# A change to a kernel

A Trainium2 kernel in raw Bass. Each change is traced through the code before it is run; then its result is given, and at the end why.

## The inputs

From the reference program:

~~~python
D_MODEL = 2048
BATCH = 1
SEQ = 256
DEPTH = 1
HEAD_DIM = 128
A_HEADS = 12
DILATED_PATTERNS = ((128, 1), (512, 4), (2048, 16))
B_HEADS = 8
M_HEADS = 4
M_HEAD_DIM = 256
MEM_LEN = 256
A_WIDTH = A_HEADS * HEAD_DIM
B_WIDTH = B_HEADS * HEAD_DIM
M_WIDTH = M_HEADS * M_HEAD_DIM
N_BRANCH = 3
BLK = 128
REL_BUCKETS = 32
REL_MAX_DIST = 2048
EPS = 1e-6
IN_WIDTHS = (A_WIDTH, A_WIDTH, A_WIDTH, A_WIDTH,
             B_WIDTH, B_WIDTH, B_WIDTH, B_WIDTH, B_HEADS,
             M_WIDTH, M_WIDTH, N_BRANCH * D_MODEL)
IN_COLS = 4 * A_WIDTH + 4 * B_WIDTH + B_HEADS + 2 * M_WIDTH + N_BRANCH * D_MODEL
kernel_name = "hybrid_gated_dilated_fox_memory_block"
_drawn_inputs = setup_inputs
def setup_inputs(seed: int = 0) -> dict:
    key = jax.random.key(seed)
    ks = jax.random.split(key, 20)
    f32 = jnp.float32
    def gain(k, shape):
        return 1.0 + 0.02 * jax.random.normal(k, shape, f32)
    return {
        "x": jax.random.normal(ks[0], (BATCH, SEQ, D_MODEL), f32),
        "mem": jax.random.normal(ks[1], (BATCH, MEM_LEN, D_MODEL), f32),
        "norm_g": gain(ks[2], (DEPTH, D_MODEL)),
        "mem_norm_g": gain(ks[3], (DEPTH, D_MODEL)),
        "w_in": jax.random.normal(ks[4], (DEPTH, D_MODEL, IN_COLS), f32) * D_MODEL ** -0.5,
        "b_forget": jnp.linspace(2.0, 6.0, B_HEADS, dtype=f32)[None]
                    + 0.1 * jax.random.normal(ks[5], (DEPTH, B_HEADS), f32),
        "b_gate": 0.02 * jax.random.normal(ks[6], (DEPTH, N_BRANCH, D_MODEL), f32),
        "rel_bias": 0.1 * jax.random.normal(ks[7], (REL_BUCKETS, A_HEADS), f32),
        "q_norm_a": gain(ks[8], (DEPTH, HEAD_DIM)),
        "k_norm_a": gain(ks[9], (DEPTH, HEAD_DIM)),
        "q_norm_b": gain(ks[10], (DEPTH, HEAD_DIM)),
        "k_norm_b": gain(ks[11], (DEPTH, HEAD_DIM)),
        "q_norm_m": gain(ks[12], (DEPTH, M_HEAD_DIM)),
        "k_norm_m": gain(ks[13], (DEPTH, M_HEAD_DIM)),
        "w_mem_kv": jax.random.normal(ks[14], (DEPTH, D_MODEL, 2 * M_WIDTH), f32) * D_MODEL ** -0.5,
        "w_proj_a": jax.random.normal(ks[15], (DEPTH, A_WIDTH, D_MODEL), f32) * A_WIDTH ** -0.5,
        "w_proj_b": jax.random.normal(ks[16], (DEPTH, B_WIDTH, D_MODEL), f32) * B_WIDTH ** -0.5,
        "w_proj_m": jax.random.normal(ks[17], (DEPTH, M_WIDTH, D_MODEL), f32) * M_WIDTH ** -0.5,
        "w_out": jax.random.normal(ks[18], (DEPTH, D_MODEL, D_MODEL), f32) * D_MODEL ** -0.5,
    }
def setup_inputs(seed=0):
    import zlib
    import numpy as np
    out = dict(_drawn_inputs(seed))
    spreads = {}
    factors = {'norm_g': 8.0,
     'mem_norm_g': 8.0,
     'b_gate': 8.0,
     'rel_bias': 8.0,
     'q_norm_a': 8.0,
     'k_norm_a': 8.0,
     'q_norm_b': 8.0,
     'k_norm_b': 8.0,
     'q_norm_m': 8.0,
     'k_norm_m': 8.0}
    for name, (base, spread) in spreads.items():
        noise = np.random.default_rng([zlib.crc32(name.encode()), seed]).standard_normal(out[name].shape)
        drawn = base * np.exp(spread * noise) if base else spread * noise
        out[name] = __import__('jax').numpy.asarray(drawn.astype(out[name].dtype))
    for name, factor in factors.items():
        out[name] = (out[name] * factor).astype(out[name].dtype)
    return out
~~~

## The kernel

This version passes the check below. Parts that the changes do not touch are left out, as marked.

~~~python
import math
import numpy as np
import concourse.bass as bass
from concourse import mybir
from concourse.alu_op_type import AluOpType as ALU
F32 = mybir.dt.float32
F32R = mybir.dt.float32r
ACT = mybir.ActivationFunctionType
AX = mybir.AxisListType
P = 128
D = 2048
S = 256
TT = S // P
KT = D // P
CW = 512
A_HEADS, B_HEADS, M_HEADS, HD, MD = 12, 8, 4, 128, 256
AW, BW, MW = A_HEADS * HD, B_HEADS * HD, M_HEADS * MD
A0 = 0
B0 = 4 * AW
F0 = B0 + 4 * BW
M0 = F0 + B_HEADS
G0 = M0 + 2 * MW
NCOLS = G0 + 3 * D
EPS = 1e-6
MASKED = 1e30
LK = 4
UK = 2
RING = 4
CU = KT // UK
BODY_U = 4 * CU
PROJ_K = (MW // P, AW // P, BW // P)
MERGE_U = 3 * CU + sum(PROJ_K) // UK
M_GROUPS = MW // CW
A_GROUPS = AW // CW
B_GROUPS = BW // CW
AB_GROUPS = A_GROUPS + B_GROUPS
GROUPS = M_GROUPS + AB_GROUPS
NCH = D // CW
OZ_M, OZ_A, OZ_B = 0, PROJ_K[0], PROJ_K[0] + PROJ_K[1]
SEG = 3 * P
S_SCORES = (0, 1)
S_PROBT = (9, 10)
S_PV = 14
S_QT, S_KT = 15, 23
S_OZT = 20
U_Z = (2, 3)
U_LOGITS = (3, 5)
U_PROBS = (4, 6)
U_COPY = (12, 13)
U_OZ = (17, 18)
U_SQ = (10, 18)
U_NORM = (13, 21)
U_EVAC = (18, 26)
U_SPLIT = (23, 24)
U_V = (27, 28)
def last_use(slot, n):
    return max(x for x in range(n) if x % RING == slot)
def x_evac(s):
    return {0: (0,), 1: (1, 2), 2: (3, 4), 3: (5, 6), 4: (7,)}.get(s, ())
def hybrid_block(nc, x, mem, norm_g, mem_norm_g, w_in, b_forget, b_gate, rel_bias,
                 q_norm_a, k_norm_a, q_norm_b, k_norm_b, q_norm_m, k_norm_m,
                 w_mem_kv, w_proj_a, w_proj_b, w_proj_m, w_out, consts, onehot, out):
    def sb(name, shape, dt=F32):
        return nc.alloc_sbuf_tensor(name, shape, dt)
    hT = [sb("hT_hi", [P, KT, S], F32R), sb("hT_lo", [P, KT, S], F32R)]
    mT = [sb("mT_hi", [P, KT, S], F32R), sb("mT_lo", [P, KT, S], F32R)]
    ozT = [sb("ozT_hi", [P, sum(PROJ_K), S], F32R), sb("ozT_lo", [P, sum(PROJ_K), S], F32R)]
    raw = sb("w_raw", [P, RING, LK, CW])
    whi = sb("w_hi", [P, RING, UK, CW], F32R)
    wlo = sb("w_lo", [P, RING, UK, CW], F32R)
    group = sb("group", [P, 8 * 1024])
    def part(at, n):
        return group[:, at:at + n]
    qT = part(0, 1024).rearrange("p (b s) -> p b s", b=4)
    kT = part(1024, 1024).rearrange("p (b s) -> p b s", b=4)
# ... lines 76 to 81 left out
    mem_sb = part(0, 2 * D).rearrange("p (t c) -> p t c", t=TT)
# ... lines 83 to 91 left out
    ident = cst[:, 0:P]
# ... lines 93 to 106 left out
    half = sb("half", [P, 8])
    gx = sb("gx", [P, KT])
# ... lines 109 to 118 left out
    inv = sb("inv", [P, 8])
    spare = sb("spare", [P, 2])
    rden = sb("rden", [P, 8])
    rel_dram = nc.dram_tensor("rel_by_distance", (A_HEADS, SEG), F32, kind="Internal").ap()
    crow_dram = nc.dram_tensor("forget_sums", (B_HEADS, S), F32, kind="Internal").ap()
    bias_dram = nc.dram_tensor("bias_tiles", (AB_GROUPS, P, 4, SEG), F32, kind="Internal").ap()
    acc = [[nc.alloc_psum_tensor(f"acc{c}{t}", [P, CW], F32) for t in range(TT)] for c in range(2)]
    side = [nc.alloc_psum_tensor(f"side{i}", [P, CW], F32) for i in range(4)]
    x_banks = side + acc[1] + side[0:2]
    sem = nc.alloc_semaphore
    load_in = [sem(f"load_in{i}") for i in range(RING)]
    x_in = [sem(f"x_in{i}") for i in range(TT)]
    gx_in, mem_in = sem("gx_in"), sem("mem_in")
    ident_in, cst_in = sem("ident_in"), sem("cst_in")
    small_in, wf_in = sem("small_in"), sem("wf_in")
    hi_done, lo_done, unit_used = sem("hi_done"), sem("lo_done"), sem("unit_used")
    chunk_taken = sem("chunk_taken")
    scores_done, logits_done, probs_done = sem("scores_done"), sem("logits_done"), sem("probs_done")
    probT_done, probT_copied, pv_done = sem("probT_done"), sem("probT_copied"), sem("pv_done")
    inv_done, rden_done, oz_done = sem("inv_done"), sem("rden_done"), sem("oz_done")
    ozT_done, oz_hi, oz_lo = sem("ozT_done"), sem("oz_hi"), sem("oz_lo")
    squares, sums, means, roots = sem("squares"), sem("sums"), sem("means"), sem("roots")
    qkT_done, qkT_evac = sem("qkT_done"), sem("qkT_evac")
    z_tanh, gains_set = sem("z_tanh"), sem("gains_set")
    bias_in, bias_out = sem("bias_in"), sem("bias_out")
    gb_in, gate_tanh = sem("gb_in"), sem("gate_tanh")
    mixed, mergedT_done, m_hi, m_lo = sem("mixed"), sem("mergedT_done"), sem("m_hi"), sem("m_lo")
    res_in, out_sem = sem("res_in"), sem("out_sem")
    pre = {n: sem("pre_" + n) for n in (
# ... lines 148 to 150 left out
    def at(n, k):
        return n + k
    x_v = x.rearrange("b (t p) d -> (b t) p d", p=P)
    mem_v = mem.rearrange("b (t p) d -> (b t) p d", p=P)
# ... lines 155 to 162 left out
    def body_chunks(kind, b):
        if kind == "m":
            return [(w_in_v[:, :, M0:], b * CW), (w_kv_v, b * CW), (w_kv_v[:, :, MW:], b * CW),
                    (w_in_v[:, :, M0 + MW:], b * CW)]
        if kind == "a":
            return [(w_in_v[:, :, A0 + i * AW:], b * CW) for i in range(4)]
        return [(w_in_v[:, :, B0 + i * BW - A_GROUPS * CW:], b * CW) for i in range(4)]
    block = nc.Block()
    with block as block:
        @block.sync
        def _(sp):
            sp.dma_start(ident, consts[:, 0:P]).then_inc(ident_in, 16)
            for t in range(TT):
                sp.dma_start(raw[:, 2 + t].rearrange("p k c -> p (k c)"), x_v[t]).then_inc(x_in[t], 16)
            def load(view, col, k, slot):
                sp.dma_start(raw[:, slot], view[:, k:k + LK, bass.ds(col, CW)]).then_inc(load_in[slot], 16)
            def loads(chunks, u0, before):
                i = 0
                for view, col, tiles in chunks:
                    for k in range(0, tiles, LK):
                        slot = i % RING
                        if i >= RING:
                            sp.wait_ge(lo_done, at(u0, 2 * (i - RING) + 2))
                        elif before is not None:
                            sp.wait_ge(lo_done, at(u0, 2 * (last_use(slot, before) - before) + 2))
                        elif slot >= 2:
                            sp.wait_ge(pre["xT"], 8)
                            sp.wait_ge(pre["sumx"], slot - 1)
                        load(view, col, k, slot)
                        if before is None and i in (1, 3):
                            sp.dma_start(mem_sb[:, i // 2], mem_v[i // 2]).then_inc(mem_in, 16)
                        if before is None and i == 3:
                            sp.dma_start(cst[:, P:], consts[:, P:]).then_inc(cst_in, 16)
                        i += 1
            def body(kind, b, u0, before):
                loads([(w, c, KT) for w, c in body_chunks(kind, b)], u0, before)
            for b in range(M_GROUPS):
                body("m", b, b * BODY_U, None if b == 0 else 2 * CU)
            ab0 = M_GROUPS * BODY_U
            body("a", 0, ab0, 2 * CU)
            with sp.Fori(1, A_GROUPS) as b:
                body("a", b, ab0 + b * BODY_U, 2 * CU)
            with sp.Fori(A_GROUPS, AB_GROUPS) as b:
                body("b", b, ab0 + b * BODY_U, 2 * CU)
            def merge(n, first, u0, before):
                c = (n - first) * CW
                views = [(w_in_v[:, :, G0 + i * D:], KT) for i in (2, 0, 1)]
                views += [(w_pm, PROJ_K[0]), (w_pa, PROJ_K[1]), (w_pb, PROJ_K[2])]
                loads([(w[:, :, first * CW:], c, tiles) for w, tiles in views], u0, before)
            m0 = GROUPS * BODY_U
            merge(0, 0, m0, 2 * CU)
            with sp.Fori(1, NCH) as n:
                merge(n, 1, m0 + n * MERGE_U, MERGE_U // 2)
            loads([(w_o, n * CW, KT) for n in range(NCH)], m0 + NCH * MERGE_U, MERGE_U // 2)
        @block.gpsimd
        def _(pool):
            pool.memset(half[:], -0.5).then_inc(pre["half"], 1)
            pool.wait_ge(pre["half"], 1)
            pool.memset(rel[32:33, :], 1.0).then_inc(pre["rel"], 1)
            pool.wait_ge(pre["rel"], 1)
            pool.wait_ge(pre["meanx"], 1)
            pool.tensor_tensor(rsx[:, 0:2], msx[:, 0:2], half[:, 0:2], ALU.pow).then_inc(pre["rootx"], 1)
            for i in range(2 * M_GROUPS):
                pool.wait_ge(means, i + 1)
                pool.tensor_tensor(rs[:, 0:4], ms[:, 0:4], half[:, 0:4], ALU.pow).then_inc(roots, 1)
                if i == 0:
                    pool.wait_ge(pre["meanm"], 1)
                    pool.wait_ge(pre["rootx"], 1)
                    pool.tensor_tensor(rsx[:, 2:4], msx[:, 2:4], half[:, 0:2], ALU.pow).then_inc(pre["rootm"], 1)
            with pool.Fori(2 * M_GROUPS, 2 * GROUPS) as i:
                pool.wait_ge(means, i + 1)
                pool.tensor_tensor(rs[:], ms[:], half[:], ALU.pow).then_inc(roots, 1)
        @block.scalar
        def _(act):
            def hi(u0, s, lc, before=BODY_U):
                ld = s // 2
                slot = ld % RING
                act.wait_ge(load_in[slot], at(16 * lc[slot], 16 * (ld // RING + 1)))
                if s >= RING:
                    act.wait_ge(unit_used, at(u0, s - RING + 1))
                elif not (isinstance(u0, int) and u0 == 0):
                    act.wait_ge(unit_used, at(u0, last_use(s, before) - before + 1))
                act.activation(whi[:, s % RING], raw[:, slot, UK * (s % 2):UK * (s % 2) + UK], ACT.Copy)\
                   .then_inc(hi_done, 1)
            act.dma_start(gx[:], norm_g.rearrange("l (p k) -> (l p) k", k=KT)).then_inc(gx_in, 16)
            act.dma_start(gm[:], mem_norm_g.rearrange("l (p k) -> (l p) k", k=KT)).then_inc(gx_in, 16)
            with nc.allow_non_contiguous_dma(reason="vectors of a few hundred words, once"):
                for i, (g, w) in enumerate(((q_norm_a, 1), (k_norm_a, 1), (q_norm_b, 1), (k_norm_b, 1),
                                            (q_norm_m, 2), (k_norm_m, 2))):
                    col = i if w == 1 else 4 + 2 * (i - 4)
                    act.dma_start(gains[:, col:col + w], g.rearrange("l (h p) -> p (l h)", p=P))\
                       .then_inc(small_in, 16)
            act.dma_start(rel[0:32, :], rel_bias).then_inc(small_in, 16)
            act.dma_start(oh[:], onehot).then_inc(small_in, 16)
            act.dma_start(bf[:], b_forget.to_broadcast([P, B_HEADS])).then_inc(small_in, 16)
            act.wait_ge(gx_in, 32)
            act.activation(spare[:, 0:1], gx[:, 0:1], ACT.Tanh)
            def tokens_hi(j):
                act.wait_ge(pre["xT"], j + 1)
                for i in range(2):
                    k = 2 * j + i
                    o = act.activation(hT[0][:, k], x_banks[j][:, i * S:(i + 1) * S], ACT.Copy, scale=gx[:, k:k + 1])
                o.then_inc(pre["x_hi"], 1)
            def beside_first(s):
                if s in (12, 13):
                    t = s - 12
                    if t:
                        act.wait_ge(pre["summ"], t)
                    act.activation(waste, mem_sb[:, t], ACT.Square, accum_out=ssx[:, 2 + t:3 + t])\
                       .then_inc(pre["summ"], 1)
                if s == 1:
                    with nc.allow_non_contiguous_dma(reason="eight columns, once"):
                        act.dma_start(wf[:], w_in_v[:, :, F0:F0 + B_HEADS]).then_inc(wf_in, 16)
                for r in range(2):
                    for j in range(4):
                        if s == 7 + 3 * r + j // 2:
                            act.wait_ge(pre["mTp"], 4 * r + j + 1)
                            for i in range(2):
                                k = 8 * r + 2 * j + i
                                o = act.activation(mT[0][:, k], side[j][:, i * S:(i + 1) * S], ACT.Copy,
                                                   scale=gm[:, k:k + 1])
                            o.then_inc(pre["mT_hi"], 1)
                if s == 9:
                    act.wait_ge(wf_in, 16)
                    act.activation(wf_hi, wf[:], ACT.Copy).then_inc(pre["wf_hi"], 1)
                if s == 17:
                    act.wait_ge(pre["vneg"], 1)
                    act.activation(ls[3][:], ls[2][:], ACT.Exp).then_inc(pre["e"], 1)
                if s == 15:
                    act.wait_ge(pre["dvec"], 1)
                    act.activation(dvec, side[2][0:A_HEADS, 0:SEG], ACT.Copy).then_inc(pre["dvec_sb"], 1)
                    act.wait_ge(pre["dvec_sb"], 1)
                    act.dma_start(rel_dram, dvec).then_inc(pre["dvec_out"], 16)
                if s == 19:
                    act.wait_ge(pre["u"], 1)
                    act.activation(ls[5][:], ls[4][:], ACT.Ln).then_inc(pre["ln"], 1)
                if s == 18:
                    act.wait_ge(pre["dvec_out"], 16)
                    for g in range(A_GROUPS):
                        for c0, n, d0 in ((0, 2 * P, 0), (P, P, 2 * P)):
                            src = bass.AP(rel_dram.tensor, g * 4 * SEG + P - 1 + c0, [[SEG, 4], [-1, P], [1, n]])
                            act.dma_start(bias_dram[g, :, :, d0:d0 + n].rearrange("p h c -> h p c"), src)\
                               .then_inc(bias_out, 16)
                if s == 25:
                    act.wait_ge(pre["crow_sb"], 1)
                    act.dma_start(crow_dram, cT).then_inc(pre["crow_out"], 16)
                if s == 27:
                    act.wait_ge(pre["crow_out"], 16)
                    for i in range(B_GROUPS):
                        act.dma_start((bias, probs)[i][:, :, 0:S], crow_dram[4 * i:4 * i + 4].rearrange("(o h) c -> o h c", o=1)
                                      .to_broadcast([P, 4, S])).then_inc(pre["crow_in"], 16)
                if s == 31:
                    for i in range(B_GROUPS):
                        act.wait_ge(pre["fbias"], 2 * i + 2)
                        act.dma_start(bias_dram[A_GROUPS + i], (bias, probs)[i]).then_inc(bias_out, 16)
            def square(kind, w, c, norm, t):
                act.wait_ge(unit_used, CU * c + CU)
                if isinstance(norm, int) and norm == 1:
                    act.wait_ge(pre["rootm"], 1)
                if isinstance(norm, int) and norm == 0:
                    act.wait_ge(pre["rootx"], 1)
                else:
                    act.wait_ge(qkT_done, at(2 * norm, 0))
                r = t + (TT if kind == "m" and w else 0)
                act.activation(qn[:, t], acc[w][t][:], ACT.Square, scale=rsx[:, r:r + 1]).then_inc(squares, 1)
            def z_post(g, t):
                act.wait_ge(unit_used, BODY_U * g + BODY_U)
                if isinstance(g, int) and g == 0:
                    act.wait_ge(pre["halfx"], 1)
                else:
                    act.wait_ge(ozT_done, at(2 * g, 0))
                act.activation(silz[:, t], acc[1][t][:], ACT.Tanh, scale=hrx[:, t:t + 1]).then_inc(z_tanh, 1)
            def evac(kind, norm, which, bank, g):
                dst = (qT, kT)[which]
# ... lines 337 to 352 left out
            def exps(kind, a, step):
# ... lines 354 to 363 left out
                else:
                    for h in (2 * step, 2 * step + 1):
                        for i, c0, n in ((2 * h, 0, 2 * P), (2 * h + 1, 2 * P, P)):
                            o = act.activation(probs[:, h, c0:c0 + n], probs[:, h, c0:c0 + n], ACT.Exp,
                                               bias=rmin[:, i:i + 1], scale=-1.0, accum_out=den[:, i:i + 1])
                o.then_inc(probs_done, 1)
            def split_oz(k0, a, bank):
                act.wait_ge(ozT_done, at(2 * a, bank + 1))
                act.wait_ge(pre["fb"], 1)
                act.activation(ozT[0][:, bass.ds(k0 + 2 * bank, 2)], side[bank][:], ACT.Copy).then_inc(oz_hi, 1)
            def attention(kind, a, k0, s):
                if s in U_PROBS:
                    exps(kind, a, U_PROBS.index(s))
                if s in U_SPLIT:
                    split_oz(k0, a, U_SPLIT.index(s))
            def body(kind, g, b, lc, attn):
                u0 = g * BODY_U
                for s in range(BODY_U):
                    if attn is None:
                        for j in x_evac(s):
                            tokens_hi(j)
                    hi(u0, s, lc)
                    if attn is None:
                        beside_first(s)
                    else:
                        if s in U_Z:
                            z_post(attn[1], U_Z.index(s))
                        attention(*attn, s)
                    for w in range(2):
                        for t in range(TT):
                            if s == U_SQ[w] + t:
                                square(kind, w, 4 * g + w, 2 * g + w, t)
                            if s == U_EVAC[w] + t:
                                evac(kind, 2 * g + w, w, t, g)
                    if attn is not None and kind == "ab" and s == 11:
                        if not (isinstance(b, int) and b == 0):
                            act.wait_ge(logits_done, at(2 * g, 0))
                            act.dma_start(bias, bias_dram[bass.ds(b, 1)].rearrange("g p h c -> (g p) h c"))\
                               .then_inc(bias_in, 16)
                        else:
                            act.wait_ge(bias_out, 16 * (2 * A_GROUPS + B_GROUPS))
                            act.dma_start(bias, bias_dram[0]).then_inc(bias_in, 16)
# ... lines 406 to 415 left out
            def merged_split(n, bank):
                act.wait_ge(mergedT_done, at(2 * n, bank + 1))
                act.wait_ge(unit_used, M_GROUPS * BODY_U)
                act.activation(mT[0][:, bass.ds(4 * n + 2 * bank, 2)], side[bank][:], ACT.Copy).then_inc(m_hi, 1)
            def merge(n, attn):
                lc = [base[s] + n * merge_l[s] for s in range(RING)]
                for s in range(MERGE_U):
# ... lines 423 to 429 left out
                    if s == 7:
# ... lines 431 to 435 left out
                        else:
                            act.wait_ge(chunk_taken, 2 * (4 * GROUPS + 6 * n))
                            for i, src in enumerate((2, 0, 1)):
                                act.dma_start(gate_b[:, i], b_gate[0, src:src + 1, bass.ds(n * CW, CW)]
                                              .to_broadcast([P, CW])).then_inc(gb_in, 16)
                    for i in range(3):
                        for t in range(TT):
# ... lines 443 to 452 left out
            for n in range(NCH):
                act.dma_start(res[n], x_c[:, :, n * CW:(n + 1) * CW]).then_inc(res_in, 16)
            for s in range(NCH * CU):
                hi(u0, s, lc, MERGE_U)
                if s in (4, 5):
                    merged_split(NCH - 1, s - 4)
                if s >= CU and s % CU == 5:
                    n = s // CU - 1
                    act.wait_ge(chunk_taken, 2 * (4 * GROUPS + 6 * NCH + n + 1))
                    act.dma_start(out_v[:, :, n * CW:(n + 1) * CW], res[n]).then_inc(out_sem, 16)
            for t in range(TT):
                act.wait_ge(chunk_taken, 2 * (4 * GROUPS + 6 * NCH + NCH - 1) + t + 1)
                act.dma_start(out_v[:, t, (NCH - 1) * CW:], res[NCH - 1][:, t]).then_inc(out_sem, 16)
            act.wait_ge(out_sem, 16 * (NCH + 1))
        @block.vector
        def _(dve):
            def lo(u0, s):
                dve.wait_ge(hi_done, at(u0, s + 1))
                dve.tensor_tensor(wlo[:, s % RING], raw[:, (s // 2) % RING, UK * (s % 2):UK * (s % 2) + UK],
                                  whi[:, s % RING].bitcast(F32), ALU.subtract).then_inc(lo_done, 1)
            def chain(name, n, ins):
                ins.then_inc(pre[name], 1)
                dve.wait_ge(pre[name], n)
            for t in range(TT):
                dve.wait_ge(x_in[t], 16)
                if t:
                    dve.wait_ge(pre["sumx"], t)
                xr = raw[:, 2 + t].rearrange("p k c -> p (k c)")
                dve.tensor_tensor_reduce(out=waste, in0=xr, in1=xr, scale=1.0, scalar=0.0, op0=ALU.mult,
                                         op1=ALU.add, accum_out=ssx[:, t:t + 1]).then_inc(pre["sumx"], 1)
            dve.wait_ge(gx_in, 32)
            def tokens_lo(j):
                dve.wait_ge(pre["x_hi"], j + 1)
                for i in range(2):
                    k = 2 * j + i
                    o = dve.scalar_tensor_tensor(hT[1][:, k], x_banks[j][:, i * S:(i + 1) * S], gx[:, k:k + 1],
                                                 hT[0][:, k].bitcast(F32), ALU.mult, ALU.subtract)
                o.then_inc(pre["x_lo"], 1)
            def norm_sums(g, norm, kind):
                heads, dim = (4, HD) if kind == "ab" else (2, MD)
                dve.wait_ge(squares, at(2 * norm, 2))
                dve.reduce_sum(ss[:, 0:2 * heads], qn.rearrange("p t (h d) -> p (t h) d", d=dim), AX.X)\
                   .then_inc(sums, 1)
                dve.wait_ge(sums, at(norm, 1))
                dve.tensor_scalar(ms[:, 0:2 * heads], ss[:, 0:2 * heads], 1.0 / dim, EPS, ALU.mult, ALU.add)\
                   .then_inc(means, 1)
            def normalise(kind, norm, w, t):
                heads, dim = (4, HD) if kind == "ab" else (2, MD)
                dve.wait_ge(roots, at(norm, 1))
                if isinstance(norm, int) and norm == 1:
                    dve.wait_ge(pre["rootm"], 1)
                r = rs[:, t * heads:(t + 1) * heads].rearrange("p (h o) -> p h o", o=1).to_broadcast([P, heads, dim])
                x = t + (TT if kind == "m" and w else 0)
                dve.scalar_tensor_tensor(qn[:, t].rearrange("p (h d) -> p h d", d=dim),
                                         acc[w][t][:].rearrange("p (h d) -> p h d", d=dim), rsx[:, x:x + 1], r,
                                         ALU.mult, ALU.mult).then_inc(chunk_taken, 1)
            def silu(g, t):
                dve.wait_ge(z_tanh, at(2 * g, t + 1))
                dve.scalar_tensor_tensor(silz[:, t], silz[:, t], 1.0, acc[1][t][:], ALU.add, ALU.mult)\
                   .then_inc(chunk_taken, 1)
# ... lines 513 to 527 left out
            def copy_probT(kind, a, step):
                dve.wait_ge(probT_done, at(2 * a, step + 1))
                if kind == "m":
                    o = dve.tensor_copy(probs_m[:, step].rearrange("p t c -> p (t c)"), side[step][:])
                else:
                    for h in (2 * step, 2 * step + 1):
                        o = dve.tensor_copy(probs[:, h], side[h][:, 0:SEG])
                o.then_inc(probT_copied, 1)
            def half_inverse(kind, a):
                n = 8 if kind == "ab" else 4
                dve.wait_ge(probs_done, at(2 * a, 2))
                dve.reciprocal(inv[:, 0:n], den[:, 0:n]).then_inc(inv_done, 1)
                dve.wait_ge(inv_done, at(a, 1))
                for t in range(TT):
                    first = t if kind == "m" else 1 - t
                    o = dve.tensor_scalar(rden[:, first:n:2], inv[:, first:n:2], hrx[:, t:t + 1], None, ALU.mult)
                o.then_inc(rden_done, 1)
# ... lines 545 to 561 left out
            def split_oz(k0, a, bank):
                dve.wait_ge(oz_hi, at(2 * a, bank + 1))
                dve.tensor_tensor(ozT[1][:, bass.ds(k0 + 2 * bank, 2)], side[bank][:].rearrange("p (k s) -> p k s", k=2),
                                  ozT[0][:, bass.ds(k0 + 2 * bank, 2)].bitcast(F32), ALU.subtract).then_inc(oz_lo, 1)
            def attention(kind, a, k0, s):
                if s in U_LOGITS:
                    logits(kind, a, U_LOGITS.index(s))
                if s in U_COPY:
                    copy_probT(kind, a, U_COPY.index(s))
                if s == U_COPY[1] + 1:
                    half_inverse(kind, a)
                if s in U_OZ:
                    gate_output(kind, a, U_OZ.index(s))
                if s in U_SPLIT:
                    split_oz(k0, a, U_SPLIT.index(s))
# ... lines 577 to 589 left out
            def beside_first(s):
# ... lines 591 to 605 left out
                if s == 8:
                    dve.wait_ge(pre["rootx"], 1)
                    dve.tensor_scalar(hrx[:], rsx[:, 0:2], 0.5, None, ALU.mult).then_inc(pre["halfx"], 1)
                if s == 9:
                    dve.wait_ge(pre["wf_hi"], 1)
                    dve.tensor_tensor(wf_lo, wf[:], wf_hi.bitcast(F32), ALU.subtract).then_inc(pre["wf_lo"], 1)
                for r in range(2):
                    for j in range(4):
                        if s == 7 + 3 * r + j // 2:
                            dve.wait_ge(pre["mT_hi"], 4 * r + j + 1)
                            for i in range(2):
                                k = 8 * r + 2 * j + i
                                o = dve.scalar_tensor_tensor(mT[1][:, k], side[j][:, i * S:(i + 1) * S],
                                                             gm[:, k:k + 1], mT[0][:, k].bitcast(F32),
                                                             ALU.mult, ALU.subtract)
                            o.then_inc(pre["mT_lo"], 1)
                if s == 14:
                    dve.wait_ge(pre["fbT"], 1)
# ... lines 624 to 649 left out
                    dve.tensor_copy(cT, side[1][0:B_HEADS, 0:S]).then_inc(pre["crow_sb"], 1)
                if s in (29, 30):
                    dve.wait_ge(pre["crow_in"], 16 * B_GROUPS)
                    dve.wait_ge(pre["ccol_sb"], 1)
                    dve.wait_ge(cst_in, 16)
                    forget_bias(s - 29)
            def body(kind, g, attn, b=None):
                u0 = g * BODY_U
                for s in range(BODY_U):
                    if attn is None:
                        for j in x_evac(s):
                            tokens_lo(j)
                    lo(u0, s)
                    if s == 9 and kind == "ab":
                        dve.wait_ge(qkT_evac, at(4 * g, 0))
                        dve.wait_ge(pre["gains"], 1)
                        dve.tensor_copy(gcur[:, 0:1], gq[:, bass.ds(b, 1)])
                        dve.tensor_copy(gcur[:, 1:2], gk[:, bass.ds(b, 1)]).then_inc(gains_set, 1)
                    if attn is None:
                        beside_first(s)
                    else:
                        for t in range(TT):
                            if s == U_Z[t] + 1:
                                silu(attn[1], t)
                        attention(*attn, s)
                    for w in range(2):
                        if s == U_SQ[w] + 1:
                            norm_sums(g, 2 * g + w, kind)
                        for t in range(TT):
                            if s == U_NORM[w] + t:
                                normalise(kind, 2 * g + w, w, t)
                    if s in U_V:
                        t = U_V.index(s)
                        dve.wait_ge(unit_used, at(u0, 3 * CU))
                        if attn is not None:
                            dve.wait_ge(pv_done, at(2 * g, 0))
                        else:
                            dve.wait_ge(pre["summ"], TT)
                        r = t + (TT if kind == "m" else 0)
                        dve.tensor_scalar(v_sb[:, t], acc[0][t][:], rsx[:, r:r + 1], None, ALU.mult)\
                           .then_inc(chunk_taken, 1)
            body("m", 0, None)
            body("m", 1, ("m", 0, OZ_M))
            body("ab", 2, ("m", 1, OZ_M + 4), 0)
            with dve.Fori(1, AB_GROUPS) as b:
                body("ab", b + M_GROUPS, ("ab", b + M_GROUPS - 1, OZ_A + 4 * (b - 1)), b)
            m0 = GROUPS * BODY_U
            c0 = 4 * GROUPS
            def mix_last(n, t, c):
                dve.wait_ge(unit_used, m0 + n * MERGE_U + MERGE_U)
                dve.wait_ge(gate_tanh, at(6 * n, 6))
                dve.wait_ge(mixed, at(4 * n, 2))
                dve.scalar_tensor_tensor(product[:, t], gates[2][:, t], 1.0, acc[1][t][:], ALU.add, ALU.mult)\
                   .then_inc(chunk_taken, 1)
                dve.wait_ge(chunk_taken, at(2 * c, t + 1))
                dve.tensor_tensor(merged[:, t], merged[:, t], product[:, t], ALU.add).then_inc(mixed, 1)
            def merged_split(n, bank):
                dve.wait_ge(m_hi, at(2 * n, bank + 1))
                dve.tensor_tensor(mT[1][:, bass.ds(4 * n + 2 * bank, 2)], side[bank][:].rearrange("p (k s) -> p k s", k=2),
                                  mT[0][:, bass.ds(4 * n + 2 * bank, 2)].bitcast(F32), ALU.subtract).then_inc(m_lo, 1)
            def merge(n, attn):
                u0, c = m0 + n * MERGE_U, c0 + 6 * n
                for s in range(MERGE_U):
# ... lines 713 to 723 left out
                    for i in range(3):
                        for t in range(TT):
                            if s == 8 * i + 10 + t:
                                dve.wait_ge(unit_used, at(u0, (i + 1) * CU))
                                dve.wait_ge(gb_in, at(48 * n, 48))
                                if attn:
# ... lines 730 to 733 left out
                    if s in (30, 31):
                        t = s - 30
                        dve.wait_ge(unit_used, at(u0, 3 * CU + PROJ_K[0] // UK))
                        dve.wait_ge(gate_tanh, at(6 * n, 2))
                        if attn:
# ... lines 739 to 741 left out
                        dve.scalar_tensor_tensor(merged[:, t], gates[0][:, t], 1.0, acc[1][t][:],
                                                 ALU.add, ALU.mult).then_inc(chunk_taken, 1)
                    if s in (36, 37):
                        t = s - 36
                        dve.wait_ge(unit_used, at(u0, MERGE_U - PROJ_K[2] // UK))
                        dve.wait_ge(gate_tanh, at(6 * n, 4))
                        dve.scalar_tensor_tensor(product[:, t], gates[1][:, t], 1.0, acc[0][t][:],
                                                 ALU.add, ALU.mult).then_inc(chunk_taken, 1)
                        dve.wait_ge(chunk_taken, at(2 * c, 9 + t))
                        dve.tensor_tensor(merged[:, t], merged[:, t], product[:, t], ALU.add).then_inc(mixed, 1)
# ... lines 752 to 756 left out
            def result(n, t):
                dve.wait_ge(unit_used, u0 + (n + 1) * CU)
                dve.wait_ge(res_in, 16 * NCH)
                dve.scalar_tensor_tensor(res[n][:, t], acc[n % 2][t][:], 0.5, res[n][:, t], ALU.mult, ALU.add)\
                   .then_inc(chunk_taken, 1)
            for s in range(NCH * CU):
                lo(u0, s)
                if s < TT:
                    mix_last(NCH - 1, s, c - 1)
                if s in (4, 5):
                    merged_split(NCH - 1, s - 4)
                if s >= CU and s % CU in (2, 3):
                    result(s // CU - 1, s % CU - 2)
            for t in range(TT):
                result(NCH - 1, t)
        @block.tensor
        def _(pe):
            def unit(u0, s, x_pair, k, banks, first, last):
                pe.wait_ge(lo_done, at(u0, s + 1))
                for j in range(UK):
                    for t in range(TT):
                        tok = slice(t * P, (t + 1) * P)
                        hi, lo = x_pair[0][:, k + j, tok], x_pair[1][:, k + j, tok]
                        pe.matmul(banks[t][:], hi, whi[:, s % RING, j], start=first and j == 0, stop=False)
                        pe.matmul(banks[t][:], hi, wlo[:, s % RING, j], start=False, stop=False)
                        o = pe.matmul(banks[t][:], lo, whi[:, s % RING, j], start=False, stop=last and j == UK - 1)
                o.then_inc(unit_used, 1)
            def chunk_free(c):
                pe.wait_ge(chunk_taken, at(2 * c, -2))
            def transposes(banks, src, done):
                for blk in range(4):
                    for t in range(TT):
                        c0 = (blk % 2) * S + t * P
                        o = pe.transpose(banks[blk // 2][:, c0:c0 + P], src[:, t, blk * P:(blk + 1) * P], ident)
                    if blk % 2:
                        o.then_inc(done, 1)
# ... lines 793 to 808 left out
            def probT(kind, a, step):
                pe.wait_ge(probs_done, at(2 * a, step + 1))
                if kind == "m":
                    for t in range(TT):
                        for k in range(TT):
                            c0 = (2 * t + k) * P
                            o = pe.transpose(side[step][:, c0:c0 + P], probs_m[:, step, t, k * P:(k + 1) * P], ident)
                else:
                    for h in (2 * step, 2 * step + 1):
                        for c0 in range(0, SEG, P):
                            o = pe.transpose(side[h][:, c0:c0 + P], probs[:, h, c0:c0 + P], ident)
                o.then_inc(probT_done, 1)
# ... lines 821 to 840 left out
            def attention(kind, a, k0, s):
                for step in range(2):
                    if s == S_SCORES[step]:
                        scores(kind, a, step)
                    if s == S_PROBT[step]:
                        probT(kind, a, step)
                if s == S_PV:
                    pv(kind, a, 0)
                    pv(kind, a, 1)
                if s == S_OZT:
                    pe.wait_ge(oz_done, at(2 * a, 2))
                    transposes(side[0:2], silz, ozT_done)
            def tokens_T(t, js):
                xk = raw[:, 2 + t].rearrange("p q c -> p (q c)").rearrange("p (i k) -> p k i", k=KT)
                for j in js:
                    if j >= 6 and t == 0:
                        pe.wait_ge(pre["x_lo"], j - 5)
                    for i in range(2):
                        c0 = i * S + t * P
                        o = pe.transpose(x_banks[j][:, c0:c0 + P], xk[:, 2 * j + i], ident)
                    if t == TT - 1:
                        o.then_inc(pre["xT"], 1)
            pe.wait_ge(ident_in, 16)
            for t in range(TT):
                pe.wait_ge(x_in[t], 16)
                tokens_T(t, range(6))
            def beside_first(s):
                if s == 1:
                    for t in range(TT):
                        tokens_T(t, range(6, 8))
                if s in (6, 9):
                    r = (6, 9).index(s)
                    pe.wait_ge(mem_in, 16 * TT)
                    pe.wait_ge(*((pre["mT_lo"], 4) if r else (pre["x_lo"], 8)))
                    for k in range(8 * r, 8 * r + 8):
                        bank = side[(k % 8) // 2]
                        for t in range(TT):
                            mk = mem_sb[:, t].rearrange("p (i k) -> p k i", k=KT)
                            c0 = (k % 2) * S + t * P
                            o = pe.transpose(bank[:, c0:c0 + P], mk[:, k], ident)
                        if k % 2:
                            o.then_inc(pre["mTp"], 1)
                if s == 12:
                    pe.wait_ge(pre["mT_lo"], 8)
                    pe.wait_ge(pre["wf_lo"], 1)
                    for k in range(KT):
                        dst = side[0][0:B_HEADS, 0:S]
                        pe.matmul(dst, wf_hi[:, k], hT[0][:, k], start=k == 0, stop=False)
                        pe.matmul(dst, wf_hi[:, k], hT[1][:, k], start=False, stop=False)
                        o = pe.matmul(dst, wf_lo[:, k], hT[0][:, k], start=False, stop=k == KT - 1)
                    o.then_inc(pre["fbT"], 1)
                if s == 13:
                    pe.wait_ge(small_in, 16 * 9)
                    pe.wait_ge(pre["rel"], 1)
                    pe.matmul(side[2][0:A_HEADS, 0:SEG], rel[:], oh[:], start=True, stop=True)\
                      .then_inc(pre["dvec"], 1)
                if s == 15:
                    pe.wait_ge(pre["fbT_sb"], 1)
                    for t in range(TT):
                        o = pe.transpose(side[1][:, t * B_HEADS:(t + 1) * B_HEADS], fbT[:, t * P:(t + 1) * P],
                                         ident[0:B_HEADS, 0:B_HEADS])
                    o.then_inc(pre["fb"], 1)
                    pe.wait_ge(pre["dvec_sb"], 1)
                if s == 22:
                    pe.wait_ge(cst_in, 16)
                    pe.wait_ge(pre["lf"], 1)
                    pe.matmul(side[0][:, 0:B_HEADS], tri[:, 0:P], ls[7][:, 0], start=True, stop=True)
                    pe.matmul(side[0][:, B_HEADS:2 * B_HEADS], tri[:, P:S], ls[7][:, 0], start=True, stop=False)
                    pe.matmul(side[0][:, B_HEADS:2 * B_HEADS], tri[:, 0:P], ls[7][:, 1], start=False, stop=True)
                    pe.matmul(side[1][0:B_HEADS, 0:S], ls[7][:, 0], tri, start=True, stop=False)
                    pe.matmul(side[1][0:B_HEADS, P:S], ls[7][:, 1], tri[:, 0:P], start=False, stop=True)\
                      .then_inc(pre["ccol"], 1)
            def body(kind, g, attn):
                u0 = g * BODY_U
                for s in range(BODY_U):
                    w = s // CU
                    if attn is None:
                        beside_first(s)
                    else:
                        attention(*attn, s)
                    for i in range(2):
                        if s == (S_QT, S_KT)[i]:
                            pe.wait_ge(chunk_taken, at(8 * g, 2 * i + 2))
                            if attn is not None:
                                pe.wait_ge(probT_copied, at(2 * g, 0))
                            if i or attn is not None:
                                pe.wait_ge(qkT_evac, at(4 * g, 2 * i))
                            transposes(side[2:4], qn, qkT_done)
                    if s % CU == 0 and (attn is not None or w >= 2):
                        chunk_free(4 * g + w)
                    if attn is None and s < CU:
                        pe.wait_ge(pre["x_lo"], s + 1)
                    x_pair = hT
                    if kind == "m" and w in (1, 2):
                        x_pair = mT
                        if attn is None and s == CU:
                            pe.wait_ge(pre["mT_lo"], 4)
                        if attn is None and s == CU + CU // 2:
                            pe.wait_ge(pre["mT_lo"], 8)
                    unit(u0, s, x_pair, UK * (s % CU), acc[w % 2], s % CU == 0, s % CU == CU - 1)
            body("m", 0, None)
            body("m", 1, ("m", 0, OZ_M))
# ... lines 943 to 976 left out
_INS = ["x", "mem", "norm_g", "mem_norm_g", "w_in", "b_forget", "b_gate", "rel_bias", "q_norm_a", "k_norm_a",
# ... lines 978 to 995 left out
def kernel(**inputs):
# ... lines 997 to 1004 left out
    for name, value in named:
        a = _np.ascontiguousarray(value)
        arrays[f"in_{name}_dram"] = a
        args.append(nc.dram_tensor(f"in_{name}_dram", a.shape, _mybir.dt.from_np(a.dtype), kind="ExternalInput").ap())
    out = nc.dram_tensor("out_dram", (1, S, D), F32, kind="ExternalOutput").ap()
# ... lines 1010 to 1013 left out
~~~

## The check

Each version is built for the chip and then run in the instruction-level simulator with its race detector on. The run must end, and the outputs must be finite and agree with the reference within bounds. A version can fail by a data race, a semaphore race, a deadlock, NaN or inf, wrong values, a read of memory that it has not written, or a refusal by the build. The simulator fills memory that was never written with NaN and refuses most reads of bytes that still belong to an earlier tile.

## Change 1, to the kernel above

~~~diff
--- before.py
+++ after.py
@@ -56,7 +56,7 @@
 def last_use(slot, n):
     return max(x for x in range(n) if x % RING == slot)
 def x_evac(s):
-    return {0: (0,), 1: (1, 2), 2: (3, 4), 3: (5, 6), 4: (7,)}.get(s, ())
+    return {0: (0, 1), 1: (2,), 2: (3, 4), 3: (5,), 4: (6,), 5: (7,)}.get(s, ())
 def hybrid_block(nc, x, mem, norm_g, mem_norm_g, w_in, b_forget, b_gate, rel_bias,
                  q_norm_a, k_norm_a, q_norm_b, k_norm_b, q_norm_m, k_norm_m,
                  w_mem_kv, w_proj_a, w_proj_b, w_proj_m, w_out, consts, onehot, out):
@@ -128,6 +128,7 @@
     sem = nc.alloc_semaphore
     load_in = [sem(f"load_in{i}") for i in range(RING)]
     x_in = [sem(f"x_in{i}") for i in range(TT)]
+    first_half_in = sem("first_half_in")
     gx_in, mem_in = sem("gx_in"), sem("mem_in")
     ident_in, cst_in = sem("ident_in"), sem("cst_in")
     small_in, wf_in = sem("small_in"), sem("wf_in")
@@ -172,8 +173,6 @@
         @block.sync
         def _(sp):
             sp.dma_start(ident, consts[:, 0:P]).then_inc(ident_in, 16)
-            for t in range(TT):
-                sp.dma_start(raw[:, 2 + t].rearrange("p k c -> p (k c)"), x_v[t]).then_inc(x_in[t], 16)
             def load(view, col, k, slot):
                 sp.dma_start(raw[:, slot], view[:, k:k + LK, bass.ds(col, CW)]).then_inc(load_in[slot], 16)
             def loads(chunks, u0, before):
@@ -188,9 +187,18 @@
                         elif slot >= 2:
                             sp.wait_ge(pre["xT"], 8)
                             sp.wait_ge(pre["sumx"], slot - 1)
-                        load(view, col, k, slot)
-                        if before is None and i in (1, 3):
-                            sp.dma_start(mem_sb[:, i // 2], mem_v[i // 2]).then_inc(mem_in, 16)
+                        if before is None and i == 0:
+                            for t in range(TT):
+                                sp.dma_start(raw[:, 2 + t].rearrange("p k c -> p (k c)"), x_v[t])\
+                                  .then_inc(x_in[t], 16)
+                                tiles_t = slice(UK * t, UK * t + UK)
+                                sp.dma_start(raw[:, slot, tiles_t], view[:, tiles_t, bass.ds(col, CW)])\
+                                  .then_inc((first_half_in, load_in[slot])[t], 16)
+                        else:
+                            load(view, col, k, slot)
+                        if before is None and i == 2:
+                            for t in range(TT):
+                                sp.dma_start(mem_sb[:, t], mem_v[t]).then_inc(mem_in, 16)
                         if before is None and i == 3:
                             sp.dma_start(cst[:, P:], consts[:, P:]).then_inc(cst_in, 16)
                         i += 1
@@ -237,7 +245,10 @@
             def hi(u0, s, lc, before=BODY_U):
                 ld = s // 2
                 slot = ld % RING
-                act.wait_ge(load_in[slot], at(16 * lc[slot], 16 * (ld // RING + 1)))
+                if isinstance(u0, int) and u0 == 0 and s == 0:
+                    act.wait_ge(first_half_in, 16)
+                else:
+                    act.wait_ge(load_in[slot], at(16 * lc[slot], 16 * (ld // RING + 1)))
                 if s >= RING:
                     act.wait_ge(unit_used, at(u0, s - RING + 1))
                 elif not (isinstance(u0, int) and u0 == 0):
@@ -255,14 +266,15 @@
             act.dma_start(rel[0:32, :], rel_bias).then_inc(small_in, 16)
             act.dma_start(oh[:], onehot).then_inc(small_in, 16)
             act.dma_start(bf[:], b_forget.to_broadcast([P, B_HEADS])).then_inc(small_in, 16)
-            act.wait_ge(gx_in, 32)
-            act.activation(spare[:, 0:1], gx[:, 0:1], ACT.Tanh)
+            act.wait_ge(pre["half"], 1)
+            act.activation(spare[:, 0:1], half[:, 0:1], ACT.Tanh)
             def tokens_hi(j):
+                act.wait_ge(gx_in, 32)
                 act.wait_ge(pre["xT"], j + 1)
                 for i in range(2):
                     k = 2 * j + i
-                    o = act.activation(hT[0][:, k], x_banks[j][:, i * S:(i + 1) * S], ACT.Copy, scale=gx[:, k:k + 1])
-                o.then_inc(pre["x_hi"], 1)
+                    act.activation(hT[0][:, k], x_banks[j][:, i * S:(i + 1) * S], ACT.Copy, scale=gx[:, k:k + 1])\
+                       .then_inc(pre["x_hi"], 1)
             def beside_first(s):
                 if s in (12, 13):
                     t = s - 12
@@ -379,10 +391,10 @@
             def body(kind, g, b, lc, attn):
                 u0 = g * BODY_U
                 for s in range(BODY_U):
+                    hi(u0, s, lc)
                     if attn is None:
                         for j in x_evac(s):
                             tokens_hi(j)
-                    hi(u0, s, lc)
                     if attn is None:
                         beside_first(s)
                     else:
@@ -473,21 +485,21 @@
             def chain(name, n, ins):
                 ins.then_inc(pre[name], 1)
                 dve.wait_ge(pre[name], n)
-            for t in range(TT):
+            def token_squares(t):
                 dve.wait_ge(x_in[t], 16)
                 if t:
                     dve.wait_ge(pre["sumx"], t)
                 xr = raw[:, 2 + t].rearrange("p k c -> p (k c)")
                 dve.tensor_tensor_reduce(out=waste, in0=xr, in1=xr, scale=1.0, scalar=0.0, op0=ALU.mult,
                                          op1=ALU.add, accum_out=ssx[:, t:t + 1]).then_inc(pre["sumx"], 1)
-            dve.wait_ge(gx_in, 32)
             def tokens_lo(j):
-                dve.wait_ge(pre["x_hi"], j + 1)
+                dve.wait_ge(gx_in, 32)
                 for i in range(2):
                     k = 2 * j + i
-                    o = dve.scalar_tensor_tensor(hT[1][:, k], x_banks[j][:, i * S:(i + 1) * S], gx[:, k:k + 1],
-                                                 hT[0][:, k].bitcast(F32), ALU.mult, ALU.subtract)
-                o.then_inc(pre["x_lo"], 1)
+                    dve.wait_ge(pre["x_hi"], k + 1)
+                    dve.scalar_tensor_tensor(hT[1][:, k], x_banks[j][:, i * S:(i + 1) * S], gx[:, k:k + 1],
+                                             hT[0][:, k].bitcast(F32), ALU.mult, ALU.subtract)\
+                       .then_inc(pre["x_lo"], 1)
             def norm_sums(g, norm, kind):
                 heads, dim = (4, HD) if kind == "ab" else (2, MD)
                 dve.wait_ge(squares, at(2 * norm, 2))
@@ -656,10 +668,12 @@
             def body(kind, g, attn, b=None):
                 u0 = g * BODY_U
                 for s in range(BODY_U):
+                    lo(u0, s)
                     if attn is None:
                         for j in x_evac(s):
                             tokens_lo(j)
-                    lo(u0, s)
+                        if s == 3:
+                            token_squares(1)
                     if s == 9 and kind == "ab":
                         dve.wait_ge(qkT_evac, at(4 * g, 0))
                         dve.wait_ge(pre["gains"], 1)
@@ -688,6 +702,7 @@
                         r = t + (TT if kind == "m" else 0)
                         dve.tensor_scalar(v_sb[:, t], acc[0][t][:], rsx[:, r:r + 1], None, ALU.mult)\
                            .then_inc(chunk_taken, 1)
+            token_squares(0)
             body("m", 0, None)
             body("m", 1, ("m", 0, OZ_M))
             body("ab", 2, ("m", 1, OZ_M + 4), 0)
@@ -774,6 +789,8 @@
             def unit(u0, s, x_pair, k, banks, first, last):
                 pe.wait_ge(lo_done, at(u0, s + 1))
                 for j in range(UK):
+                    if isinstance(u0, int) and u0 + s < CU:
+                        pe.wait_ge(pre["x_lo"], k + j + 1)
                     for t in range(TT):
                         tok = slice(t * P, (t + 1) * P)
                         hi, lo = x_pair[0][:, k + j, tok], x_pair[1][:, k + j, tok]
@@ -854,14 +871,18 @@
                 xk = raw[:, 2 + t].rearrange("p q c -> p (q c)").rearrange("p (i k) -> p k i", k=KT)
                 for j in js:
                     if j >= 6 and t == 0:
-                        pe.wait_ge(pre["x_lo"], j - 5)
+                        pe.wait_ge(pre["x_lo"], 2 * (j - 5))
                     for i in range(2):
                         c0 = i * S + t * P
                         o = pe.transpose(x_banks[j][:, c0:c0 + P], xk[:, 2 * j + i], ident)
                     if t == TT - 1:
                         o.then_inc(pre["xT"], 1)
+            def keep_clock(n):
+                for _ in range(n):
+                    pe.transpose(acc[0][0][:, 0:P], ident, ident)
             pe.wait_ge(ident_in, 16)
             for t in range(TT):
+                keep_clock((18, 16)[t])
                 pe.wait_ge(x_in[t], 16)
                 tokens_T(t, range(6))
             def beside_first(s):
@@ -871,7 +892,7 @@
                 if s in (6, 9):
                     r = (6, 9).index(s)
                     pe.wait_ge(mem_in, 16 * TT)
-                    pe.wait_ge(*((pre["mT_lo"], 4) if r else (pre["x_lo"], 8)))
+                    pe.wait_ge(*((pre["mT_lo"], 4) if r else (pre["x_lo"], KT)))
                     for k in range(8 * r, 8 * r + 8):
                         bank = side[(k % 8) // 2]
                         for t in range(TT):
@@ -928,8 +949,6 @@
                             transposes(side[2:4], qn, qkT_done)
                     if s % CU == 0 and (attn is not None or w >= 2):
                         chunk_free(4 * g + w)
-                    if attn is None and s < CU:
-                        pe.wait_ge(pre["x_lo"], s + 1)
                     x_pair = hT
                     if kind == "m" and w in (1, 2):
                         x_pair = mT
~~~

### Trace

1. The diff, hunk by hunk.
- `x_evac`: banks are evacuated at s = 0:(0,1), 1:(2), 2:(3,4), 3:(5), 4:(6), 5:(7).
- New semaphore `first_half_in`.
- SP: the x loads move inside `loads` at i = 0; weight load 0 splits into `raw[:, 0, 0:2]` (`first_half_in`) and `raw[:, 0, 2:4]` (`load_in[0]`); both `mem_sb` loads move to i = 2.
- ACT `hi`: unit 0 uses `first_half_in`.
- ACT: the warm-up Tanh reads `half`; `tokens_hi` increments `x_hi` per k (16 in all).
- ACT `body`: `hi` precedes `tokens_hi`.
- DVE: `token_squares(t)` becomes a function; `tokens_lo` counts `x_hi` and `x_lo` per k.
- DVE `body`: `lo` precedes `tokens_lo`; `token_squares(1)` runs at s = 3; `token_squares(0)` runs before the first body.
- PE `unit`: `x_lo >= k + j + 1` for units 0 to 7.
- PE: `x_lo` thresholds double; `keep_clock` transposes `ident` into `acc[0][0][:, 0:P]`.
- PE: the per-unit `x_lo >= s + 1` is removed.

2. Split load. t = 0 fills k-tiles 0:2, which `hi(0, 0)` reads as `raw[:, 0, 0:2]` after `first_half_in >= 16`. `hi(0, 1)` reads 2:4 after `load_in[0] >= 16`. `load_in[0]` still gains 16 for load 0. The next slot-0 load (i = 4) follows `lo_done >= 2`, so `hi(0, 8)` meets 32 from one DMA only. Each semaphore has a single transfer in flight.

3. `mem_sb` loads. Both increment `mem_in`, and PE takes only the full `16 * TT` = 32. They now follow SP's `xT >= 8` and `sumx >= 1`, later than the old first load. The ACT reads at s = 12, 13 sit behind `mTp`, which follows `mem_in >= 32`.

4. Cycle through SP. Load i = 2 needs `xT >= 8`, `sumx >= 1`; i = 3 needs `sumx >= 2`. `token_squares(1)` sits at DVE s = 3, after `lo(3)` and `tokens_lo(5)`. `lo(3)` needs `hi(3)`, slot 1, loaded unconditionally at i = 1. Slot 3 is first needed by `hi(6)`. `xT` 7 and 8 come from PE `beside_first(1)`, after unit 0 (`lo_done >= 1`, `x_lo >= 2`), with `x_lo >= 2` and `>= 4`; all are produced at s = 0. ACT `hi(4)` needs slot 2 and `unit_used >= 1`, both then available. Unit 3 needs `x_lo` 8 (j = 3, s = 2); unit 5 needs 12 (j = 5, s = 3); unit 7 needs 16 (j = 7, s = 5). `hi(5)` needs `unit_used >= 2`, and unit 1 needs only `x_lo` 4. The chain advances to the end.

5. `token_squares(1)` neighbours. It writes `waste` after `sumx >= 1`. ACT's `waste` write at s = 12 follows `mTp`, which follows `x_lo >= 16`, produced at DVE s = 5 after the s = 3 instruction, and ACT `hi(6)` follows the slot-3 load that takes `sumx >= 2`; that semaphore chain orders them. The reader of `ssx` is in left-out lines 591 to 605.

6. Warm-up. `pool.memset(half[:], -0.5).then_inc(pre["half"], 1)` writes `half` before ACT's `pre["half"] >= 1`. Tanh of -0.5 is finite. `gx_in >= 32` stands in both `tokens_hi` and `tokens_lo`; `gm` reads at s = 7 come later on each queue.

7. `keep_clock`. It writes `acc[0][0]`, which is not among `x_banks = side + acc[1] + side[0:2]`. It follows `ident_in >= 16`. Unit 0 opens with `start=True` over the whole bank. The Trainium skill, "PSUM — Partial Sum Buffer", states that matmuls start and complete in program order, so the transposes land before the overwrite. Unit 0 also follows `xT` increments on later PE instructions through `x_lo`. No other engine touches that bank before `unit_used >= 8`.

8. PE reuse of banks. j = 6 writes `side[0]` after `x_lo >= 2` (k = 0, 1 read); j = 7 writes `side[1]` after `x_lo >= 4`. Each `x_lo` follows its `x_hi`, so ACT's reads are finished too. `acc[1]` is first written at unit 8, after `x_lo >= 16`. The s = 6 transposes take `x_lo >= KT` = 16.

9. `hT` reads. Unit s reads k = 2s + j after `x_lo >= 2s + j + 1`, exactly the write of `hT[1][:, k]`, itself behind `hT[0][:, k]`. In the Fori bodies `u0` is a register or at least 32, so the condition is false there.

10. ACT against DVE on one bank. Does the finer count let both engines into `x_banks[j]` together? Before, `tokens_lo(j)` began with `x_hi >= j + 1`, incremented on the second activation, so ACT had left bank j. Now, for j = 0:
- ACT i = 0 reads `side[0][:, 0:256]`, `x_hi` becomes 1.
- ACT i = 1 reads `side[0][:, 256:512]` directly after, with no wait between.
- DVE i = 0 passes `dve.wait_ge(pre["x_hi"], k + 1)` at 1 and reads `side[0][:, 0:256]`.
`side[0]` is `[P, 512]` fp32, 2 KiB, one bank on all four quadrants. ACT's i = 1 read has no edge to DVE's i = 0 read in either direction: ACT takes no `x_lo`, and DVE takes 2 only before its i = 1. `lo(0)` needs only `hi_done >= 1`, earlier on ACT. The same page states that a ScalarE read and a VectorE read of one bank and quadrant collide, even at disjoint columns, with wrong data for the readers. The pair is unordered for every j from 0 to 7, and since DVE starts as ACT's first copy completes, the two overlap in time as well.

11. Weighing. The semaphore counts agree, no cycle appears, and the new operands are legal and written. Step 10 leaves one fault, present on every schedule as a missing edge: ACT's read of `side[0][:, 256:512]` beside DVE's read of `side[0][:, 0:256]`, at s = 0 of the first body. The doubt is whether the detector counts two reads at disjoint columns as a bank conflict. The forecast is a data race of the PSUM bank kind at the first evacuation.

Verdict before the run: it fails with a data race (chance of passing: 27 in 100).

### Result

The version failed with a data race.

~~~text
PsumBankConflict: PSUM bank conflict (core 0): DVE READ(side0) and the earlier Activation READ(side0) both use PSUM bank 4, partitions 0-31, and nothing orders them: the earlier instruction is Activation instruction #15 and engine DVE is only synchronized with Activation instructions through #14.
Prior Instruction I-700 : ACT Activation out=[dt.float32r@hT_hi_set+256:[[4096, 128], [1, 256]]] in=[dt.float32@side0_set+256:[[512, 128], [1, 256]], 0, dt.float32@gx_set+1:[[16, 128], [1, 1]], 0] func=ActivationFunctionType.Copy  update:S[pre_x_hi]++1
Current Instruction I-2087 : DVE TensorScalarPtr wait:S[pre_x_hi]>=1 out=[dt.float32r@hT_lo_set:[[4096, 128], [1, 256]]] in=[dt.float32@side0_set:[[512, 128], [1, 256]], dt.float32@gx_set:[[16, 128], [1, 1]], dt.float32@hT_hi_set:[[4096, 128], [1, 256]]] op0=AluOpType.mult reverse0=False op1=AluOpType.subtract reverse1=False apply_transpose=False is_tensor_scalar_addr=False is_scalar_tensor_tensor=True is_tensor_tensor_scan=False negate_second_output=False  update:S[pre_x_lo]++1
~~~

## Trying a fix

Step 10 found it: Activation #15 (I-700) is the k = 1 copy of `side0_set+256`, and I-2087 waits only for `S[pre_x_hi]>=1`, reaching #14. `tokens_lo(j)` must await both copies, count `2 * j + 2`; `x_lo` may stay per k.

~~~diff
--- before.py
+++ after.py
@@ -495,7 +495,7 @@
             def tokens_lo(j):
                 dve.wait_ge(gx_in, 32)
+                dve.wait_ge(pre["x_hi"], 2 * j + 2)
                 for i in range(2):
                     k = 2 * j + i
-                    dve.wait_ge(pre["x_hi"], k + 1)
                     dve.scalar_tensor_tensor(hT[1][:, k], x_banks[j][:, i * S:(i + 1) * S], gx[:, k:k + 1],
                                              hT[0][:, k].bitcast(F32), ALU.mult, ALU.subtract)\
~~~

Both ACT copies of bank j now precede either DVE read, for all eight j, and the last wait is for 16, the total. ACT needs no `x_lo` between the two copies, so no cycle arises; PE still takes `x_lo` per k. Banks 6 and 7 reuse `side[0]` and `side[1]` only after both DVE reads. The remaining risk is a hidden fault in the moved `token_squares(1)` beside the left-out lines that likely read `ssx`. Chance of passing: 88 in 100.

The patched version passed the check.

The run confirms that waiting for both ACT copies of a bank removes the reported conflict and exposes no further fault in the check; the patched version was not run on a chip. The patch cures the fault. It gives up DVE's first read of a bank beside ACT's second copy, while `x_lo` stays per k. `tokens_hi` could also go back to one `x_hi` increment per bank, with the wait at `j + 1`.

## Why change 1 failed

The rule comes from the Trainium skill, "PSUM — Partial Sum Buffer": two engines may not use one bank and quadrant at once, read against read and disjoint columns included. That page reports error 1004 and wrong data for readers whose accesses overlap, so a chip would be harmed too where the two reads overlap in time (not run). Before the change, `x_hi` rose only on a bank's second copy.

The trace in hindsight. Step 10 decided it. The result settles the doubt of step 11: the detector counts two reads at disjoint columns of one bank as a conflict.

Step 8 is false in "`acc[1]` is first written at unit 8": `x_banks = side + acc[1] + side[0:2]` makes `acc[1][0]` and `acc[1][1]` banks j = 4 and 5, which `tokens_T` writes before the first body. Unit 8 is their first rewrite, and it does follow `x_lo >= 16`, so the step's conclusion stands.

Step 5 left the reader of `ssx` to left-out lines; the patched version passed with `token_squares(1)` at s = 3. Step 10's "overlap in time as well" is likely, not run; the message shows the missing order.

To carry over. When a handoff semaphore between two engines is made finer than one increment per PSUM tensor, check whether the pieces share a bank and quadrant. Every access of the one engine to that bank and quadrant must then be ordered, before or after, against every access of the other, even when both only read disjoint columns. A wait that covers the first engine's last access there is one way to do it.
